# A change to a kernel

A Trainium2 kernel in raw Bass for eight cores. Each change is traced through the code before it is run; then its result is given, and at the end why.

## The inputs

From the reference program:

~~~python
D_MODEL = 1024
BATCH = 16
SEQ = 256
DEPTH = 1
DEC_BATCH = 8
DEC_SEQ = 1024
PAST_LEN = 512
GRID_W = 64
MIX_W = D_MODEL
RET_W = MIX_W // 2
RET_HEADS = 4
RET_HEAD_DIM = RET_W // RET_HEADS
SSD_W = MIX_W - RET_W
SSD_HEAD_DIM = 64
SSD_HEADS = SSD_W // SSD_HEAD_DIM
SSD_GROUPS = 2
SSD_STATE = 128
HEADS_PER_GROUP = SSD_HEADS // SSD_GROUPS
CONV_W = 5
CONV_CH = SSD_W + 2 * SSD_GROUPS * SSD_STATE
CHUNK = 64
D_FF = -(-8 * D_MODEL // (3 * 256)) * 256
ROPE_BASE = 10000.0
EPS = 1e-6
ALPHA = (2.0 * DEPTH) ** 0.25
BETA = (8.0 * DEPTH) ** -0.25
IN_SPLITS = (RET_W, 2 * RET_W, 3 * RET_W, 4 * RET_W, 4 * RET_W + SSD_W, 4 * RET_W + SSD_W + CONV_CH)
IN_COLS = 4 * RET_W + SSD_W + CONV_CH + SSD_HEADS
kernel_name = "hymba_retention_ssd_prefix_flow_step"
def setup_inputs(seed: int = 0) -> dict:
    key = jax.random.key(seed)
    ks = jax.random.split(key, 32)
    f32 = jnp.float32
    nrm = lambda k, shape, s: jax.random.normal(k, shape, f32) * s
    gamma0 = 1.0 - 2.0 ** (-5.0 - np.arange(RET_HEADS))
    logit0 = jnp.asarray(np.log(gamma0 / (1.0 - gamma0)), f32)
    dt_f = jnp.exp(jax.random.uniform(ks[12], (DEPTH, SSD_HEADS), f32, np.log(1e-3), np.log(1e-1)))
    dt_b = jnp.exp(jax.random.uniform(ks[13], (DEPTH, SSD_HEADS), f32, np.log(1e-3), np.log(1e-1)))
    inv_sp = lambda d: d + jnp.log(-jnp.expm1(-d))
    return {
        'x_prompt': nrm(ks[0], (BATCH, SEQ, D_MODEL), 1.0),
        'x_sample': nrm(ks[1], (DEC_BATCH, DEC_SEQ, D_MODEL), 1.0),
        'state_ret': nrm(ks[2], (DEC_BATCH, DEPTH, 2, RET_HEADS, RET_HEAD_DIM, RET_HEAD_DIM), 0.1),
        'state_ssd': nrm(ks[3], (DEC_BATCH, DEPTH, 2, SSD_HEADS, SSD_STATE, SSD_HEAD_DIM), 0.1),
        'c': nrm(ks[4], (DEC_BATCH, D_MODEL), 1.0),
        'c_ctx': nrm(ks[5], (D_MODEL,), 0.5),
        'w_in': nrm(ks[6], (DEPTH, D_MODEL, IN_COLS), D_MODEL ** -0.5),
        'ret_decay_fwd': logit0[None, :] + nrm(ks[7], (DEPTH, RET_HEADS), 0.05),
        'ret_decay_bwd': logit0[None, :] + nrm(ks[8], (DEPTH, RET_HEADS), 0.05),
        'conv_w': nrm(ks[9], (DEPTH, CONV_W, CONV_CH), CONV_W ** -0.5),
        'conv_b': nrm(ks[10], (DEPTH, CONV_CH), 0.02),
        'dt_bias_fwd': inv_sp(dt_f),
        'dt_bias_bwd': inv_sp(dt_b),
        'a_log_fwd': jnp.log(jax.random.uniform(ks[14], (DEPTH, SSD_HEADS), f32, 1.0, 16.0)),
        'a_log_bwd': jnp.log(jax.random.uniform(ks[15], (DEPTH, SSD_HEADS), f32, 1.0, 16.0)),
        'd_skip': 1.0 + nrm(ks[16], (DEPTH, SSD_HEADS), 0.1),
        'ssd_norm_w': 1.0 + nrm(ks[17], (DEPTH, SSD_W), 0.1),
        'w_out': nrm(ks[18], (DEPTH, MIX_W, D_MODEL), BETA * MIX_W ** -0.5),
        'ln1_g': 1.0 + nrm(ks[19], (DEPTH, D_MODEL), 0.05),
        'ln1_b': nrm(ks[20], (DEPTH, D_MODEL), 0.02),
        'w_gate': nrm(ks[21], (DEPTH, D_MODEL, D_FF), D_MODEL ** -0.5),
        'w_up': nrm(ks[22], (DEPTH, D_MODEL, D_FF), D_MODEL ** -0.5),
        'w_down': nrm(ks[23], (DEPTH, D_FF, D_MODEL), BETA * D_FF ** -0.5),
        'ln2_g': 1.0 + nrm(ks[24], (DEPTH, D_MODEL), 0.05),
        'ln2_b': nrm(ks[25], (DEPTH, D_MODEL), 0.02),
        'w_ada': nrm(ks[26], (DEPTH, D_MODEL, 6 * D_MODEL), 0.5 * D_MODEL ** -0.5),
        'b_ada': nrm(ks[27], (DEPTH, 6 * D_MODEL), 0.02),
    }
~~~

## The kernel

This version passes the check below. Parts that the changes do not touch are left out, as marked.

~~~python
import contextlib
import itertools
import math
import numpy as np
import concourse.bass as bass
import concourse.mybir as mybir
from concourse.bass_utils import run_bass_kernel_spmd
F32 = mybir.dt.float32
BF16 = mybir.dt.bfloat16
U8 = mybir.dt.uint8
AF = mybir.ActivationFunctionType
ALU = mybir.AluOpType
SZ = {F32: 4, BF16: 2}
D = 1024
NT = 1536
NTT = 12
INC = 3592
DFF = 2816
EPS = 1e-6
ALPHA = 2.0 ** 0.25
NEG = -32768.0
K = 1024
SEQS = [(0, 8), (8, 2), (10, 2)]
LSC = -0.5 * math.log(128.0)
CF_IDENT, CF_UTRI, CF_ONES, CF_DELTA, CF_POSF, CF_POSB, CF_TAIL, CF_COS, CF_SIN = 0, 128, 256, 384, 512, 640, 768, 772, 1796
CF_N = 2820
CB_IDENT, CB_ONES, CB_MF, CB_MB, CB_SELROW, CB_SELBIAS, CB_N = 0, 128, 256, 768, 1280, 3328, 5376
R_LN1G, R_LN1B, R_LN2G, R_LN2B, R_NW, R_CONVB, R_BADA, R_SMALL, R_N = 0, 1024, 2048, 3072, 4096, 4608, 5632, 11776, 11824
C_CVEC, C_BADA, C_CONVW, C_CONVB, C_LN1G, C_LN1B, C_N = 0, 16, 64, 104, 112, 120, 128
class Tally:
    def __init__(self, nc, stack, counted):
        self.nc, self.stack, self.counted = nc, stack, counted
        self.sems, self.count, self.told, self.bank, self.group = {}, {}, {}, {}, {}
    def sem(self, name):
        if name not in self.sems:
            self.sems[name] = self.stack.enter_context(self.nc.semaphore(name))
        return self.sems[name]
    def tick(self, name, *events, by=1):
        self.count[name] = self.count.get(name, 0) + by
        for event in events:
            assert event not in self.told, event
            self.told[event] = (name, self.count[name])
        return self.sem(name), by
    def on(self, *event):
        if self.counted is None:
            return self.sem("pe_done"), 1
        name, value = self.counted[event]
        return self.sem(name), value
    def now(self, name):
        return self.sem(name), self.count[name]
class Waits:
    def __init__(self, engine):
        self.engine, self.past = engine, {}
    def wait_ge(self, sem, value):
        if value > self.past.get(sem.name, 0):
            self.past[sem.name] = value
            self.engine.wait_ge(sem, value)
def _host_consts():
    p = np.arange(128)[:, None].astype(np.float64)
    cf = np.zeros((128, CF_N), np.float32)
    j = np.arange(128)[None, :]
    cf[:, CF_IDENT:CF_IDENT + 128] = (p == j)
# ... lines 63 to 71 left out
    t_col = (tt % 64).astype(np.float64)
    inv = 10000.0 ** (-np.arange(32, dtype=np.float64) / 32.0)
    ang = np.concatenate([t_row[:, None] * inv[None, :], t_col[:, None] * inv[None, :]], axis=-1)
    cos = np.cos(ang).T
    sin = np.sin(ang).T
    cf[:, CF_COS:CF_COS + 1024] = np.concatenate([cos, cos], 0)
    cf[:, CF_SIN:CF_SIN + 1024] = np.concatenate([-sin, sin], 0)
    cb = np.zeros((128, CB_N), np.float32)
    cb[:, CB_IDENT:CB_IDENT + 128] = (p == j)
    cb[:, CB_ONES:CB_ONES + 128] = 1.0
    mf = np.where(p <= j, 0.0, NEG)
    mb = np.where(p > j, 0.0, NEG)
    cb[:, CB_MF:CB_MF + 512] = np.tile(mf, (1, 4))
    cb[:, CB_MB:CB_MB + 512] = np.tile(mb, (1, 4))
    k = np.arange(128)
    selrow = np.zeros((128, 16, 128), np.float32)
    for hd in range(16):
        selrow[(k < 96) & (k % 32 == hd), hd, :] = 1.0
    cb[:, CB_SELROW:CB_SELROW + 2048] = selrow.reshape(128, 2048)
    selb = np.zeros((128, 2, 8, 128), np.float32)
    for d in range(2):
        for h in range(8):
            selb[(k < 96) & (k % 32 == 16 + d * 8 + h), d, h, :] = 1.0
    cb[:, CB_SELBIAS:CB_SELBIAS + 2048] = selb.reshape(128, 2048)
    return cf, cb
CTS = [4, 5, 6, 7, 0, 1, 2, 3]
TILES = [8, 9, 10, 11, 0, 1, 2, 3, 4, 5, 6, 7]
SSD_SEQ = [1, 2, 0]
BLOCKS = [(n, i) for n in range(3) for i in range(SEQS[SSD_SEQ[n]][1])]
BLK = [SEQS[SSD_SEQ[n]][0] + i for n, i in BLOCKS]
def conv_steps():
    for r in range(10):
        for ck in range(3):
            if r < 8:
                if ck == 0:
                    yield ("diag", r)
                yield ("proj", r, ck)
            if 1 <= r <= 8:
                yield ("conv", r - 1, ck)
# ... lines 111 to 242 left out
    before = None
# ... lines 244 to 277 left out
        before = t
# ... lines 279 to 305 left out
def mid_steps():
    yield from ssd_steps()
    yield from ret_steps()
def ffn_steps():
    for sl in range(2, 11):
        yield ("slot", sl)
        for ft in (2 * sl, 2 * sl + 1):
            for ck in range(3):
                yield ("ffn", ft, ck)
        if sl == 3:
            yield ("mod", 40)
            yield ("mod", 44)
            yield ("gatecols",)
        if sl == 4:
            yield ("gaterows", 1)
def write_program(counted):
    nc = bass.Bass("TRN2", target_bir_lowering=False)
    di = lambda name, shape: nc.dram_tensor(name, list(shape), F32, kind="ExternalInput").ap()
    do = lambda name, shape: nc.dram_tensor(name, list(shape), F32, kind="ExternalOutput").ap()
# ... lines 325 to 340 left out
    gscr_d = nc.dram_tensor("gscr", [4, 1024], F32, kind="Internal").ap()
# ... lines 342 to 344 left out
    T = Tally(nc, st, counted)
    tick, on = T.tick, T.on
    ARENA = 212800
    arena = nc.alloc_sbuf_tensor("arena", [128, ARENA], U8)
    psum = nc.alloc_psum_tensor("psum", [128, 4096], F32)
    def V(off, n, dt):
        off = int(off)
        assert off % 4 == 0 and off + n * SZ[dt] <= ARENA, (off, n)
        return arena[:, off:off + n * SZ[dt]].bitcast(dt)
    def PS(b, n=512, off=0):
        return psum[:, b * 512 + off:b * 512 + off + n]
    def in_bank(group, n=512, off=0):
        return PS(T.bank[group], n, off)
    def empty(*group):
        return ("emptied",) + group
    def bcast_row(off, n):
        return rows_d[0:1, off:off + n].partition_broadcast(128).rearrange("p a n -> p (a n)")
    def v4(a):
        return a.rearrange("p (h e) -> p h e", h=4)
    def bc4(a):
        return a.unsqueeze(2).to_broadcast([128, 4, 128])
    def v8(a):
        return a.rearrange("p (h e) -> p h e", h=8)
    def bc8(a):
        return a.unsqueeze(2).to_broadcast([128, 8, 64])
# ... lines 370 to 372 left out
    def small(n, dt=F32):
        a = V(place[0], n, dt)
        place[0] += (n * SZ[dt] + 3) // 4 * 4
        assert place[0] <= 5 * K, place[0]
        return a
# ... lines 378 to 393 left out
    BT = V(80 * K, 2 * NT, BF16).rearrange("p (g t) -> p g t", g=2)
    CT = V(86 * K, 2 * NT, BF16).rearrange("p (g t) -> p g t", g=2)
# ... lines 396 to 404 left out
    XW, XOFF = 1552, [2, 1030, 1290]
    diagw = V(104 * K, 5 * 5 * 128, BF16).rearrange("p (c j m) -> p c j m", c=5, j=5)
    xbcR = [V(116 * K + i * 3104, XW, BF16) for i in range(3)]
    xsT = [V(186 * K + i * 3 * K, NT, BF16) for i in range(2)]
    place[0] = 152 * K
    def table(n, dt=F32):
        a = V(place[0], n, dt)
        place[0] += n * SZ[dt]
        assert place[0] <= 177 * K
        return a.rearrange("p (b d) -> p b d", b=NTT)
    cstS = V(136 * K, 5120, BF16)
    EXPO = V(146 * K, 576, F32).rearrange("p (b d) -> p b d", b=NTT)
    rsT = V(146 * K + 2304, NT, BF16)
    X, AX, DT, LA, LNDT, CUM, TOT, UU, LL = [table(192) for _ in range(9)]
    RSRC, EXPIN, SPL3, R1, H1B = table(384), table(576), table(1152), table(384), table(384, BF16)
    MASK = [cstS[:, 0:512], cstS[:, 512:1024]]
    selrow = cstS[:, 1024:3072].rearrange("p (a m) -> p a m", a=16)
    selbias = cstS[:, 3072:5120].rearrange("p (d n) -> p d n", d=2)
    nwb = V(146 * K + 5376, 512, F32)
    WB = [[V(128 * K + i * 4 * K + d * 2 * K, 1024, BF16) for d in range(2)] for i in range(2)]
    dI = V(154 * K, 1024, BF16).rearrange("p (h m) -> p h m", h=8)
    xswB = [[V(156 * K + (d * 2 + i) * K, 512, BF16) for i in range(2)] for d in range(2)]
    Sst = [[V((160 + o) * K, 512, F32) for o in two] for two in ((4, 0), (4, 2), (0, 6))]
    SvF = [V(168 * K + i * K, 512, BF16) for i in range(2)]
    Rall = V(170 * K, 8 * 512, BF16).rearrange("p (b f) -> p b f", b=8)
    RallP = [V((205 + i) * K, 512, BF16) for i in range(2)]
    y1B = [V(178 * K + i * 2 * K, 512, F32) for i in range(2)]
    y2t = V(182 * K, 512, F32)
    y2bB = [V(184 * K + i * K, 512, BF16) for i in range(2)]
    ropeA = [V(186 * K + i * 4 * K, 512, F32) for i in range(2)]
    ropeB = [V(188 * K + i * 4 * K, 512, F32) for i in range(2)]
    rRall = V(128 * K, 8 * 512, BF16).rearrange("p (b f) -> p b f", b=8)
    rSB = {si: [V(o * K + d * 2 * K, 512, F32) for d in range(2)] for si, o in ((0, 136), (1, 170), (2, 158))}
# ... lines 438 to 453 left out
    RING = ["a0", "a8", "a4", "a12", "BC", "xs", "wz", "a24", "a28", "wv", "a32", "a36", "wq", "a16", "a20", "wk", "wg",
            "wo0", "wo1", "f0", "f1", "f2", "a40", "a44"] + ["f%d" % i for i in range(3, 11)] + ["d0", "d1", "d4", "d5"]
    slot = {w: i % 4 for i, w in enumerate(RING)}
    IN_COL = {"BC": 3072, "xs": 2560, "wz": 2048, "wv": 1024, "wq": 0, "wk": 512, "wg": 1536}
    def wview(w, k=8, n=512, off=0):
        return V(o_ring + slot[w] * SLOT + off, k * n, BF16).rearrange("p (k n) -> p k n", k=k)
    def wmod(ft0):
        return wview("a%d" % ft0)
    wBC, wxs, wz, wv, wq, wk, wg = wview("BC", n=520), wview("xs"), wview("wz"), wview("wv"), wview("wq"), wview("wk"), wview("wg")
    wo = [wview("wo0"), wview("wo1")]
    def wdown(ft):
        sl = ft // 4
        if sl in (2, 3):
            return V({2: 74 * K, 3: 92 * K}[sl], 4096, BF16).rearrange("p (k n) -> p k n", k=4)[:, ft % 4, :]
        return wview("d%d" % sl, 4 if sl < 5 else 2, 1024)[:, ft % 4, :]
    def projw(r):
        return (wBC, r) if r < 4 else (wxs, r - 4)
    def xcols(xb, ck, shift=0):
        if ck < 2:
            return xb[:, XOFF[0] + ck * 512 + shift:XOFF[0] + (ck + 1) * 512 + shift]
        return xb[:, XOFF[1] + shift:XOFF[1] + 520 + shift].rearrange("p (s t) -> p s t", s=2)[:, :, 0:256]
    def by_seq(a, ck):
        return a if ck < 2 else a.rearrange("p (s t) -> p s t", s=2)
    def conv_out(ct):
        return xsT[ct % 2] if ct < 4 else BT[:, ct - 4, :] if ct < 6 else CT[:, ct - 6, :]
# ... lines 479 to 484 left out
    def kblk(b):
        return kT[:, b // 4, :, (b % 4) * 128:(b % 4) * 128 + 128]
    def oT(kt, t):
        if kt < 4:
            return gT[:, t // 4, kt, (t % 4) * 128:(t % 4) * 128 + 128]
        return oTs[:, t, (kt - 4) * 128:(kt - 3) * 128]
    def ends(si, i):
        big = SEQS[si][1] == 8
        return big or i > 0, big or i < SEQS[si][1] - 1
    def Rv(n, i):
        return Rall[:, i, :] if n == 2 else RallP[n]
    def rRv(si, i):
        return rRall[:, {0: i, 1: 0, 2: 1}[si], :]
# ... lines 498 to 501 left out
    def changes(d, si, i):
        big, last = SEQS[si][1] == 8, SEQS[si][1] - 1
        if d:
            return (i > 0 or not big), (not big and i == last)
        return (i < last or not big), (not big and i == 0)
# ... lines 507 to 524 left out
    def tensor(pe):
        w = Waits(pe)
        turn = {}
        def take(ring, *group):
            n = turn.get(ring, 0)
            turn[ring] = n + 1
            b = ring[n % len(ring)]
            if b in T.group:
                w.wait_ge(*on(*empty(*T.group[b])))
            T.group[b], T.bank[group] = group, b
            return b
        def full(b):
            return tick("pe_done", T.group[b])
        def fm(b, wv, j, ck, src):
            for kt in range(8):
                ins = pe.matmul(PS(b), lhsT=wv[:, kt, j * 128:(j + 1) * 128], rhs=src[:, kt, ck * 512:(ck + 1) * 512],
                                start=kt == 0, stop=kt == 7)
            ins.then_inc(*full(b))
        def tm(b, wv, t):
            for kt in range(8):
                ins = pe.matmul(PS(b), lhsT=hT[:, kt, t * 128:(t + 1) * 128], rhs=wv[:, kt, 0:512], start=kt == 0, stop=kt == 7)
            ins.then_inc(*full(b))
        def turned(b, j, src):
            return pe.matmul(PS(b, 128, j * 128), lhsT=src, rhs=ident_b[:], start=True, stop=True)
        def mod(ft0, ring):
            w.wait_ge(*on("ring", "a%d" % ft0))
            b = take(ring, "mod", ft0)
            for j in range(4):
                for kt in range(8):
                    ins = pe.matmul(PS(b, 2, j * 2), lhsT=wmod(ft0)[:, kt, j * 128:(j + 1) * 128], rhs=scv3[:, kt, :],
                                    start=kt == 0, stop=kt == 7)
            ins.then_inc(*full(b))
        LOW, HIGH = (0, 1, 2, 3), (4, 5, 6, 7)
# ... lines 558 to 577 left out
        for kind, *a in conv_steps():
            if kind == "proj":
                r, ck = a
                wv, j = projw(r)
                if r == 0:
                    w.wait_ge(*on("ring", "BC"))
                    w.wait_ge(*on("h_act", ck, 6))
                    w.wait_ge(*on("h_dve", ck, 7))
                if r == 4:
                    w.wait_ge(*on("ring", "xs"))
# ... lines 588 to 626 left out
        def state_sum(b, xw, blk):
            for g in range(2):
                ins = pe.matmul(PS(b, 256, g * 256), lhsT=B_tm[:, blk, g * 128:(g + 1) * 128], rhs=xw[:, g * 256:(g + 1) * 256],
                                start=True, stop=True)
            ins.then_inc(*full(b))
        def cross(b, tok, state):
            for g in range(2):
                ins = pe.matmul(PS(b, 256, g * 256), lhsT=CT[:, g, tok:tok + 128], rhs=state[:, g * 256:(g + 1) * 256],
                                start=True, stop=True)
            ins.then_inc(*full(b))
        def key_ready(blk):
            for j in range(4):
                w.wait_ge(*(on("k_act", j, 2) if blk >= 8 else on("rope", "k", j, blk // 4)))
        def query_ready(blk):
            for j in range(4):
                w.wait_ge(*(on("q_act", j, 2) if blk >= 8 else on("rope", "q", j, blk // 4)))
        def ffn(ft, ck, ring):
            sl, jt = ft // 2, ft % 2
            w.wait_ge(*on("h2_act", ck, 6))
            w.wait_ge(*on("h2_dve", ck, 7))
            w.wait_ge(*on("ring", "f%d" % sl))
            fm(take(ring, "gate", ft, ck), wview("f%d" % sl, 8, 256), jt, ck, h2T)
            w.wait_ge(*on("ringu", "f%d" % sl))
            fm(take(ring, "up", ft, ck), wview("f%d" % sl, 8, 256, 4096), jt, ck, h2T)
        for kind, *a in mid_steps():
# ... lines 652 to 660 left out
            if kind == "mod":
                mod(a[0], RING3)
            if kind == "rst":
                w.wait_ge(*on("split"))
                for ck in range(3):
                    b = take((6, 7), "rsT", ck)
                    for j in range(4):
                        ins = pe.transpose(out=PS(b, 128, j * 128)[0:96, :], in_=SPL3[:, ck * 4 + j, :], identity=ident_f)
                    ins.then_inc(*full(b))
            if kind == "decay":
                s, d = a
                tok = BLK[s] * 128
                w.wait_ge(*on("conv_act", 3, 2))
                w.wait_ge(*on("rsT", "sb", 2))
                w.wait_ge(*on("cstS"))
                w.wait_ge(*on("constb"))
                for half in range(2):
                    b = take((3, 4), "decay", s, d, half)
                    pe.matmul(PS(b), lhsT=ident_b[:], rhs=MASK[d], start=True, stop=False)
                    pe.matmul(PS(b), lhsT=rsT[0:96, tok:tok + 128], rhs=selbias[0:96, d, half * 512:(half + 1) * 512],
                              start=False, stop=False)
                    for h in range(4):
                        ins = pe.matmul(PS(b, 128, h * 128), lhsT=selrow[0:96, d * 8 + half * 4 + h, :], rhs=rsT[0:96, tok:tok + 128],
                                        start=False, stop=h == 3)
                    ins.then_inc(*full(b))
            if kind == "scores":
                s = a[0]
                tok = BLK[s] * 128
                b = take((5,), "scores", s)
                for g in range(2):
                    ins = pe.matmul(PS(b, 128, g * 128), lhsT=BT[:, g, tok:tok + 128], rhs=CT[:, g, tok:tok + 128],
                                    start=True, stop=True)
                ins.then_inc(*full(b))
            if kind == "back":
                n, i = a
                if changes(1, SSD_SEQ[n], i)[0]:
                    w.wait_ge(*on("B_tm", 1, 2))
                    w.wait_ge(*on("xw", 1, n, i))
                    state_sum(take(RING3, "stB", n, i), xswB[1][xw_turn[(1, n, i)]], SEQS[SSD_SEQ[n]][0] + i)
            if kind == "cross":
# ... lines 701 to 703 left out
                if has_f:
                    w.wait_ge(*on("sv", s))
                    cross(take((6,), "crossF", s), BLK[s] * 128, SvF[s % 2])
                if has_b:
                    w.wait_ge(*on("Rv", n, i))
                    cross(take((7,), "crossB", s), BLK[s] * 128, Rv(n, i))
            if kind == "ysum":
                s = a[0]
                blk = BLK[s]
                Pm = WB[s % 2][0].rearrange("p (h t) -> p h t", h=8)
                w.wait_ge(*on("xs_tm", 7, 2))
# ... lines 715 to 717 left out
                for h in range(8):
                    pe.matmul(PS(b, 64, h * 64), lhsT=Pm[:, h, :], rhs=xs_tm[:, blk, h * 64:(h + 1) * 64], start=True, stop=False)
                    ins = pe.matmul(PS(b, 64, h * 64), lhsT=dI[:, h, :], rhs=xs_tm[:, blk, h * 64:(h + 1) * 64], start=False, stop=True)
                ins.then_inc(*full(b))
# ... lines 722 to 740 left out
            if kind == "gaterows":
                w.wait_ge(*on("gcm", 0))
                b = take(RING3, "gaterows", 0)
                pe.transpose(out=PS(b, 128)[0:16, :], in_=gcm[:, 0:16], identity=ident_f).then_inc(*full(b))
            if kind == "rkey" and changes(*a)[0]:
                blk = SEQS[a[1]][0] + a[2]
# ... lines 747 to 794 left out
            if kind == "rnorm":
                si, i = a
                w.wait_ge(*on("sq", si, i))
                b = take(RING3, "rnorm", si, i)
                pe.matmul(PS(b), lhsT=ones_b[:], rhs=sqB[ret_turn[(si, i)] % 2][:], start=True, stop=True).then_inc(*full(b))
            if kind == "wout":
                t, half = a
                w.wait_ge(*on("ring", "wo%d" % half))
                w.wait_ge(*on("oTs", BLK.index(t)))
                si = 0 if t < 8 else 1 if t < 10 else 2
                w.wait_ge(*on("gv", si, t - SEQS[si][0]))
# ... lines 806 to 818 left out
        ALL = (0, 1, 2, 3, 4, 5, 6, 7)
        for kind, *a in ffn_steps():
# ... lines 821 to 824 left out
            if kind == "gaterows":
                w.wait_ge(*on("gcm", 1))
                b = take(ALL, "gaterows", 1)
                pe.transpose(out=PS(b, 128)[0:16, :], in_=gcm[:, 0:16], identity=ident_f).then_inc(*full(b))
        for n, t in enumerate(TILES):
            bs = [take(ALL, "down", t, half) for half in range(2)]
# ... lines 831 to 844 left out
    def scalar(act):
        w = Waits(act)
        def did(*events):
            return tick("act_done", *events)
        def previous():
            return T.now("act_done")
        def copy(out, in_):
            return act.activation(out=out, in_=in_, func=AF.Copy)
        def square(after, t, half, junk):
            hs = slice(half * 512, (half + 1) * 512)
            w.wait_ge(*on(after, t, half))
            act.activation(out=junk[:, hs], in_=x1[t][:, hs], func=AF.Square, accum_out=s2B[t % 2][:, half:half + 1]
                           ).then_inc(*did((after + "sq", t, half)))
        def rstd(after, t, what):
            q = t % 2
            w.wait_ge(*on(after, t))
            act.activation(out=rstdL[q][:, 0:1], in_=vB[q][:, 0:1], func=AF.Ln, bias=epsb[:, 0:1], scale=-1.0).then_inc(*did())
            w.wait_ge(*previous())
            act.activation(out=rstdL[q][:, 0:1], in_=rstdL[q][:, 0:1], func=AF.Exp, scale=-0.5).then_inc(*did((what, t)))
        def silu(ft, ck):
            m = ffn_turn[(ft, ck)]
            if m >= 2:
                w.wait_ge(*on("aT", *ffn_at[m - 2]))
            w.wait_ge(*on("gate", ft, ck))
            act.activation(out=sg[m % 2][:], in_=in_bank(("gate", ft, ck)), func=AF.Silu).then_inc(*did(("sg", ft, ck), empty("gate", ft, ck)))
# ... lines 870 to 883 left out
        for kt in (0, 2, 4, 6):
# ... lines 885 to 887 left out
            act.activation(out=hT[:, kt, 0:512], in_=xTf[:, kt, :], func=AF.Identity, bias=sh1[:, kt, 0:1],
                           scale=sc1p3[:, kt, 0:1]).then_inc(*did(("h_act", 0, kt)))
        for ck in (1, 2):
            cond = ck // 2
            for kt in (0, 2, 4, 6):
                w.wait_ge(*on("xT", ck, kt))
                act.activation(out=hT[:, kt, ck * 512:(ck + 1) * 512], in_=in_bank(("xT", ck, kt)), func=AF.Identity,
                               bias=sh1[:, kt, cond:cond + 1], scale=sc1p3[:, kt, cond:cond + 1]
                               ).then_inc(*did(("h_act", ck, kt), empty("xT", ck, kt)))
        for kind, *a in conv_steps():
            if kind == "proj" and a[1] == 1:
# ... lines 899 to 927 left out
        for kind, *a in mid_steps():
            if kind == "rst":
                w.wait_ge(*on("EXPIN"))
                w.wait_ge(*on("h_dve", 0, 5))
                act.activation(out=EXPO, in_=EXPIN, func=AF.Exp).then_inc(*did(("EXPO",)))
            if kind == "rowtab":
# ... lines 934 to 951 left out
            if kind == "decay":
# ... lines 953 to 955 left out
                for half in range(2):
                    w.wait_ge(*on("decay", s, d, half))
                    act.activation(out=WB[s % 2][d][:, half * 512:(half + 1) * 512], in_=in_bank(("decay", s, d, half)), func=AF.Exp
                                   ).then_inc(*did(("Wexp", s, d, half), empty("decay", s, d, half)))
            if kind == "bsave":
                n, i = a
                si = SSD_SEQ[n]
                if ends(si, i)[1]:
                    w.wait_ge(*on("rsT", 2))
                    w.wait_ge(*(on("s0s", 1) if (n, i) == (2, 7) else on("SB", n, i + 1)))
                    copy(Rv(n, i), Sst[n][1][:]).then_inc(*did(("Rv", n, i)))
# ... lines 967 to 985 left out
            if kind == "turn":
                s = a[0]
                w.wait_ge(*on("turn", s))
                copy(oTs[:, BLK[s], :], in_bank(("turn", s))).then_inc(*did(("oTs", s), empty("turn", s)))
            if kind == "k" and a[1] == 2:
                j = a[0]
# ... lines 992 to 1055 left out
    def vector(dve):
        w = Waits(dve)
        def did(*events):
            return tick("dve_done", *events)
        def previous():
            return T.now("dve_done")
        def tt(out, in0, in1, op):
            return dve.tensor_tensor(out=out, in0=in0, in1=in1, op=op)
        def ts(out, in0, s1, op0, s2=None, op1=None):
            if op1 is None:
                return dve.tensor_scalar(out=out, in0=in0, scalar1=s1, scalar2=None, op0=op0)
            return dve.tensor_scalar(out=out, in0=in0, scalar1=s1, scalar2=s2, op0=op0, op1=op1)
        def stt(out, in0, scalar, in1, op0, op1, **kw):
            return dve.scalar_tensor_tensor(out=out, in0=in0, scalar=scalar, in1=in1, op0=op0, op1=op1, **kw)
        def modulate(dst, group, scale, bias, event):
            w.wait_ge(*on(*group))
            ts(dst, in_bank(group), scale, ALU.mult, bias, ALU.add).then_inc(*did(event, empty(*group)))
        def mod(ft0):
            w.wait_ge(*on("mod", ft0))
            tt(modT[:, ft0 * 2:(ft0 + 4) * 2].rearrange("p (f c) -> p f c", c=2),
               in_bank(("mod", ft0), 8).rearrange("p (f c) -> p f c", c=2),
               cols[:, C_BADA + ft0:C_BADA + ft0 + 4].unsqueeze(2).to_broadcast([128, 4, 2]), ALU.add
               ).then_inc(*did(("modT", ft0), empty("mod", ft0)))
        def diag(r):
            for jj in (0, 2, 4):
                ct = CTS[r]
                ins = ts(diagw[:, r % 5][:, jj, :], ident_f[:], cols[:, C_CONVW + ct * 5 + jj:C_CONVW + ct * 5 + jj + 1], ALU.mult)
                ins.then_inc(*did(*([("diag_dve", r)] if jj == 4 else [])))
# ... lines 1084 to 1106 left out
        for ft0 in (0, 8, 4, 12):
# ... lines 1108 to 1111 left out
            if ft0 in (8, 12):
                w.wait_ge(*previous())
                for kt in ((1, 3) if ft0 == 8 else (5, 7)):
                    w.wait_ge(*on("xTf", kt))
                    ts(hT[:, kt, 0:512], xTf[:, kt, :], sc1p3[:, kt, 0:1], ALU.mult, sh1[:, kt, 0:1], ALU.add).then_inc(*did(("h_dve", 0, kt)))
        for ck in (1, 2):
            cond = ck // 2
            for kt in (1, 3, 5, 7):
                modulate(hT[:, kt, ck * 512:(ck + 1) * 512], ("xT", ck, kt), sc1p3[:, kt, cond:cond + 1], sh1[:, kt, cond:cond + 1],
                         ("h_dve", ck, kt))
        w.wait_ge(*on("xT", 2, 7))
        for kind, *a in conv_steps():
# ... lines 1124 to 1132 left out
            if kind == "xtr" and a[0] >= 4:
                r, ck = a
                w.wait_ge(*on("xtr", r, ck))
                dve.tensor_copy(out=xs_tm[:, ck * 4:ck * 4 + 4, CTS[r] * 128:(CTS[r] + 1) * 128],
                                in_=in_bank(("xtr", r, ck)).rearrange("p (t c) -> p t c", t=4)
                                ).then_inc(*did(("xs_tm", r, ck), empty("xtr", r, ck)))
            if kind == "dt":
                w.wait_ge(*on("dt"))
                dve.tensor_copy(out=dtraw[:], in_=in_bank(("dt",), 96)).then_inc(*did(empty("dt")))
                w.wait_ge(*previous())
                w.wait_ge(*on("h_act", 0, 6))
                tt(X.rearrange("p b (d h) -> p b d h", d=2), dtr3.unsqueeze(2).to_broadcast([128, NTT, 2, 8]),
                   smalls[:, 0:16].rearrange("p (d h) -> p d h", d=2).unsqueeze(1).to_broadcast([128, NTT, 2, 8]), ALU.add
                   ).then_inc(*did(("X",)))
            if kind == "tab2":
                w.wait_ge(*on("AX"))
                ts(UU, AX, 1.0, ALU.add).then_inc(*did(("UU",)))
            if kind == "tab3":
                w.wait_ge(*on("LL"))
                ts(UU, UU, -1.0, ALU.add, 1e-30, ALU.max).then_inc(*did())
                w.wait_ge(*previous())
                dve.reciprocal(out=UU, in_=UU).then_inc(*did())
                w.wait_ge(*previous())
                tt(LL, LL, UU, ALU.mult).then_inc(*did())
                ts(X, X, 0.0, ALU.max).then_inc(*did(("Xpos",)))
                w.wait_ge(*previous())
                tt(AX, AX, LL, ALU.mult).then_inc(*did())
                w.wait_ge(*previous())
                tt(DT, X, AX, ALU.add).then_inc(*did())
                w.wait_ge(*previous())
                ts(DT, DT, 1e-30, ALU.max).then_inc(*did(("DT",)))
# ... lines 1164 to 1211 left out
        def key(d, si, i):
            kw = kwB[d][kw_turn[(d, si, i)]]
            before = kw_before[(d, si, i)]
            if before:
                w.wait_ge(*on(*before))
            w.wait_ge(*on("tailw"))
            w.wait_ge(*on("rkey", d, si, i))
            tt(v4(kw[:]), v4(in_bank(("rkey", d, si, i))), bc4(tailw[:, d * 4:d * 4 + 4]), ALU.mult
               ).then_inc(*did(("kw", d, si, i), empty("rkey", d, si, i)))
        def state(d, si, i):
            S = rSB[si][d]
            w.wait_ge(*on("rstate", d, si, i))
            if changes(d, si, i)[1]:
                dve.tensor_copy(out=S[:], in_=in_bank(("rstate", d, si, i))).then_inc(*did(("rS", d, si, i), empty("rstate", d, si, i)))
            else:
                w.wait_ge(*on("rSdec", d, si, i))
                tt(S[:], S[:], in_bank(("rstate", d, si, i)), ALU.add).then_inc(*did(("rS", d, si, i), empty("rstate", d, si, i)))
        def residual(group, t, half, gate, after):
            u = x1[t]
            hs = slice(half * 512, (half + 1) * 512)
            b = in_bank((group, t, half))
            w.wait_ge(*on(group, t, half))
            tt(b, b, gate[:, hs], ALU.mult).then_inc(*did())
            w.wait_ge(*previous())
            stt(u[:, hs], u[:, hs], ALPHA, b, ALU.mult, ALU.add, accum_out=s1B[t % 2][:, half:half + 1]
                ).then_inc(*did((after, t, half), empty(group, t, half)))
        def variance(after, t, what):
            q = t % 2
            w.wait_ge(*on(after, t, 1))
            ts(mB[q][:, 0:1], s1B[q][:, 0:1], s1B[q][:, 1:2], ALU.add, 1.0 / 1024.0, ALU.mult).then_inc(*did())
            w.wait_ge(*on(after + "sq", t, 1))
            ts(qB[q][:, 0:1], s2B[q][:, 0:1], s2B[q][:, 1:2], ALU.add, 1.0 / 1024.0, ALU.mult).then_inc(*did())
            w.wait_ge(*previous())
            stt(vB[q][:, 0:1], mB[q][:, 0:1], mB[q][:, 0:1], qB[q][:, 0:1], ALU.mult, ALU.subtract).then_inc(*did((what, t)))
        def gated(ft, ck):
            m = ffn_turn[(ft, ck)]
            for si in (1, 2):
                for d in range(2):
                    w.wait_ge(*on("oret", si, d))
            w.wait_ge(*on("sg", ft, ck))
            w.wait_ge(*on("up", ft, ck))
            tt(aT[ft][:, ck * 512:(ck + 1) * 512], sg[m % 2][:], in_bank(("up", ft, ck)), ALU.mult
               ).then_inc(*did(("aT", ft, ck), empty("up", ft, ck)))
        def gate_columns(which, ft0):
            if which == 1:
                w.wait_ge(*on("gaterows", 0))
            w.wait_ge(*on("modT", ft0))
            w.wait_ge(*on("modT", ft0 + 4))
            dve.tensor_copy(out=gcm[:].rearrange("p (c f) -> p c f", c=2), in_=modT[:, ft0 * 2:ft0 * 2 + 16].rearrange("p (f c) -> p c f", c=2)
                            ).then_inc(*did(("gcm", which)))
        def gate_rows(which):
            if which == 1:
                w.wait_ge(*on("gscr", 0))
            w.wait_ge(*on("gaterows", which))
            dve.tensor_copy(out=gst[0:16, :], in_=in_bank(("gaterows", which), 128)[0:16, :]
                            ).then_inc(*did(("gst", which), empty("gaterows", which)))
        for kind, *a in mid_steps():
            if kind == "rst":
                for ck in range(3):
                    w.wait_ge(*on("rsT", ck))
                    w.wait_ge(*on("h_act", 0, 4))
                    dve.tensor_copy(out=rsT[0:96, ck * 512:(ck + 1) * 512], in_=in_bank(("rsT", ck))[0:96, :]
                                    ).then_inc(*did(("rsT", "sb", ck), empty("rsT", ck)))
                w.wait_ge(*on("rsT", 2))
                w.wait_ge(*on("EXPO"))
                for h in range(8):
# ... lines 1278 to 1302 left out
            if kind == "weigh":
                s = a[0]
                W = WB[s % 2]
# ... lines 1306 to 1312 left out
            if kind == "back" and changes(1, SSD_SEQ[a[0]], a[1])[0]:
                n, i = a
                S = Sst[n][1]
# ... lines 1316 to 1344 left out
            if kind == "state" and changes(0, SSD_SEQ[BLOCKS[a[0]][0]], BLOCKS[a[0]][1])[0]:
                s = a[0]
                n, i = BLOCKS[s]
                S = Sst[n][0]
# ... lines 1349 to 1439 left out
    def gpsimd(pool):
        w = Waits(pool)
        def did(*events):
            return tick("pool_done", *events)
        def tt(out, in0, in1, op):
            return pool.tensor_tensor(out=out, in0=in0, in1=in1, op=op)
        def load(name, src, k=8, n=512):
            pool.dma_start(out=wview(name, k, n), in_=src.rearrange("(k p) n -> p k n", p=128)
                           ).then_inc(*tick("ring%d" % slot[name], ("ring", name), by=16))
        def load_ada(ft0):
            load("a%d" % ft0, w_ada_d[:, ft0 * 128:ft0 * 128 + 512])
        def load_in(name, n=512):
            load(name, w_in_d[:, IN_COL[name]:IN_COL[name] + n], n=n)
        def load_ffn(sl):
            name = "f%d" % sl
            c0 = sl * 256
            load(name, w_gate_d[:, c0:c0 + 256], n=256)
            pool.dma_start(out=wview(name, 8, 256, 4096), in_=w_up_d[:, c0:c0 + 256].rearrange("(k p) n -> p k n", p=128)
                           ).then_inc(*tick("ringu%d" % slot[name], ("ringu", name), by=16))
        def load_down(sl):
            nft = 4 if sl < 5 else 2
            src = w_down_d[sl * 512:sl * 512 + nft * 128, :]
            if sl in (2, 3):
                pool.dma_start(out=V({2: 74 * K, 3: 92 * K}[sl], 4096, BF16).rearrange("p (k n) -> p k n", k=4),
                               in_=src.rearrange("(k p) n -> p k n", p=128)).then_inc(*tick("wd%d" % sl, ("wd", sl), by=16))
            else:
                load("d%d" % sl, src, nft, 1024)
        def diag(r):
            for jj in (1, 3):
                ct = CTS[r]
                ins = pool.tensor_scalar(out=diagw[:, r % 5][:, jj, :], in0=ident_f[:],
                                         scalar1=cols[:, C_CONVW + ct * 5 + jj:C_CONVW + ct * 5 + jj + 1], scalar2=None, op0=ALU.mult)
                ins.then_inc(*did(*([("diag_pool", r)] if jj == 3 else [])))
        for ft0 in (0, 8, 4, 12):
            load_ada(ft0)
        pool.dma_start(out=V(1536, 256, BF16), in_=cb_d[:, 0:256]).then_inc(*tick("constb", ("constb",), by=16))
        for r in range(3):
            for c0, c1 in ((0, 2), (1026, 1030), (1286, 1290), (1546, 1548)):
                ins = pool.memset(xbcR[r][:, c0:c1], 0.0)
                ins.then_inc(*did(*([("pads", r)] if c0 == 1546 else [])))
        w.wait_ge(*on("mod", 0))
# ... lines 1481 to 1483 left out
        w.wait_ge(*on("mod", 4))
        load_in("wz")
        w.wait_ge(*on("mod", 12))
        load_ada(24)
        w.wait_ge(*on("xT", 2, 7))
        w.wait_ge(*on("consts"))
        w.wait_ge(*on("cols"))
        for kind, *a in conv_steps():
            if kind == "diag":
                if a[0] >= 5:
                    w.wait_ge(*on("conv", a[0] - 5, 2))
                diag(a[0])
            if kind == "conv" and a == [0, 0]:
                w.wait_ge(*on("h_act", 0, 0))
                w.wait_ge(*on("h_dve", 0, 1))
                pool.dma_start(out=cstS[:], in_=cb_d[:, CB_MF:CB_MF + 5120]).then_inc(*tick("cstS", ("cstS",), by=16))
            if kind == "conv" and a == [4, 0]:
                w.wait_ge(*on("proj", 3, 2))
                w.wait_ge(*on("dt"))
                load_ada(28)
        w.wait_ge(*on("proj", 7, 2))
        load_in("wv")
        def tail(d, n, i, blk):
            before = xw_before[(d, n, i)]
            if before:
                w.wait_ge(*on(*before))
            w.wait_ge(*on("xs_tm", 7, 2))
            w.wait_ge(*on("rsT", 2))
            w.wait_ge(*on("EXPO"))
            tt(v8(xswB[d][xw_turn[(d, n, i)]][:]), v8(xs_tm[:, blk, :]), bc8(EXPO[:, blk, 16 + d * 8:24 + d * 8]), ALU.mult
               ).then_inc(*did(("xw", d, n, i)))
        def decay(d, n, blk, event):
            S = Sst[n][d]
            tt(v8(S[:]), v8(S[:]), bc8(EXPO[:, blk, 32 + d * 8:40 + d * 8]), ALU.mult).then_inc(*did(event))
        def rope(kind, j, ck, dst):
            m = rope_turn[(kind, j, ck)]
            w.wait_ge(*on("turned", kind, j, ck))
            tt(dst, ropeA[m % 2][:], ropeB[m % 2][:], ALU.add).then_inc(*did(("rope", kind, j, ck)))
        for kind, *a in mid_steps():
            if kind == "decay" and a == [1, 0]:
                w.wait_ge(*on("z", 7))
                load_ada(32)
# ... lines 1526 to 1568 left out
            if kind == "ysum":
                s = a[0]
                w.wait_ge(*on("y1", s))
                w.wait_ge(*on("z_act", BLK[s]))
                tt(y1B[s % 2][:], y1B[s % 2][:], z_tm[:, BLK[s], :], ALU.mult).then_inc(*did(("yz", s)))
            if kind == "k" and a[1] < 2:
                rope("k", *a, kT[:, a[1], a[0], :])
            if (kind == "rkey" and a[0] == 1 or kind == "rsave") and changes(int(kind == "rkey"), *a[-2:]) == (True, False):
# ... lines 1577 to 1583 left out
                S = rSB[si][d]
# ... lines 1585 to 1603 left out
        def ln1(t):
            w.wait_ge(*on("lng1"))
            w.wait_ge(*on("lnb1"))
            w.wait_ge(*on("h2t", t // 4, 7))
            w.wait_ge(*on("x1n", t))
            tt(x1[t][:], x1[t][:], lng1[:], ALU.mult).then_inc(*did(("x1g", t)))
            w.wait_ge(*on("x1g", t))
            tt(x1[t][:], x1[t][:], lnb1[:], ALU.add).then_inc(*did(("x1a", t)))
# ... lines 1612 to 1637 left out
    def sync(sp):
        w = Waits(sp)
        def x_load(ck, half):
            t0 = ck * 4 + half * 2
            sp.dma_start(out=V(62 * K + t0 * 4 * K, 2048, F32).rearrange("p (j f) -> p j f", j=2),
                         in_=x_d[t0 * 128:(t0 + 2) * 128, :].rearrange("(j p) f -> p j f", p=128)
                         ).then_inc(*tick("x_%d" % (ck * 2 + half), ("x", ck * 2 + half), by=16))
        sp.dma_start(out=cols[:], in_=cols_d[:, :]).then_inc(*tick("cols", ("cols",), by=16))
        sp.dma_start(out=V(0, 384, F32), in_=cf_d[:, 0:384]).then_inc(*tick("consts", ("consts",), by=16))
        sp.dma_start(out=smalls[:], in_=bcast_row(R_SMALL, 48)).then_inc(*tick("smalls", ("smalls",), by=16))
        sp.dma_start(out=tailpos[:], in_=cf_d[:, CF_TAIL:CF_TAIL + 2]).then_inc(*tick("tailpos", ("tailpos",), by=16))
        x_load(0, 0)
        x_load(0, 1)
        w.wait_ge(*on("ring", "a4"))
        x_load(1, 0)
        x_load(1, 1)
        w.wait_ge(*on("ring", "a12"))
        x_load(2, 0)
        x_load(2, 1)
        w.wait_ge(*on("conv", 4, 2))
        sp.dma_start(out=cos_t, in_=cf_d[:, CF_COS:CF_COS + 1024]).then_inc(*tick("cos", ("cos",), by=16))
        sp.dma_start(out=sin_t, in_=cf_d[:, CF_SIN:CF_SIN + 1024]).then_inc(*tick("sin", ("sin",), by=16))
        w.wait_ge(*on("xtr", 7, 2))
        sp.dma_start(out=tpos, in_=cf_d[:, CF_DELTA:CF_DELTA + 384]).then_inc(*tick("tpos", ("tpos",), by=16))
        def state_out(n, d, event):
            si = SSD_SEQ[n]
            w.wait_ge(*on(*event))
            sp.dma_start(out=ossd_d[si - 1, d].rearrange("h n e -> n h e"), in_=Sst[n][d].rearrange("p (h e) -> p h e", h=8)
                         ).then_inc(*tick("ossd%d%d" % (n, d), ("ossd", n, d), by=16))
        w.wait_ge(*on("rsT", "sb", 2))
        w.wait_ge(*on("EXPO"))
        sp.dma_start(out=Sst[2][1][:], in_=sssd_d[:, 512:1024]).then_inc(*tick("s0s1", ("s0s", 1), by=16))
        sp.dma_start(out=nwb[:], in_=bcast_row(R_NW, 512)).then_inc(*tick("nwb", ("nwb",), by=16))
        state_out(0, 1, ("SB", 0, 0))
        state_out(1, 1, ("SB", 1, 0))
        w.wait_ge(*on("ossd", 0, 1))
        sp.dma_start(out=Sst[2][0][:], in_=sssd_d[:, 0:512]).then_inc(*tick("s0s0", ("s0s", 0), by=16))
        state_out(0, 0, ("SF", 1))
        state_out(1, 0, ("SF", 3))
        def gate_rows(which):
            w.wait_ge(*on("gst", which))
            sp.dma_start(out=gscr_d[which * 2:which * 2 + 2, :].rearrange("c (f p) -> (c f) p", p=128), in_=gst[0:16, :]
                         ).then_inc(*tick("gscr", ("gscr", which), by=16))
        def gate_bcast(which, dsts, name):
            w.wait_ge(*on("gscr", which))
            for c in range(2):
                sp.dma_start(out=dsts[c], in_=gscr_d[which * 2 + c:which * 2 + c + 1, :].partition_broadcast(128).rearrange("p a n -> p (a n)")
                             ).then_inc(*tick("%s_%d" % (name, c), (name, c), by=16))
        def x_again(t):
            sp.dma_start(out=x1[t][:], in_=x_t[t]).then_inc(*tick("x1_%d" % t, ("x1", t), by=16))
        def ret_out(si, d, event):
            w.wait_ge(*on(*event))
            sp.dma_start(out=oret_d[si - 1, d].rearrange("h p e -> p h e"), in_=v4(rSB[si][d][:])
                         ).then_inc(*tick("oret%d%d" % (si, d), ("oret", si, d), by=16))
        w.wait_ge(*on("ysum", 11))
        sp.dma_start(out=rSB[0][1][:], in_=sret_d[:, 512:1024]).then_inc(*tick("s0r1", ("s0r", 1), by=16))
        sp.dma_start(out=rSB[0][0][:], in_=sret_d[:, 0:512]).then_inc(*tick("s0r0", ("s0r", 0), by=16))
        w.wait_ge(*on("y2b", 11))
        x_again(8)
# ... lines 1697 to 1721 left out
        w.wait_ge(*on("wout", 11, 1))
        sp.dma_start(out=lng1[:], in_=bcast_row(R_LN1G, 1024)).then_inc(*tick("lng1", ("lng1",), by=16))
        sp.dma_start(out=lnb1[:], in_=bcast_row(R_LN1B, 1024)).then_inc(*tick("lnb1", ("lnb1",), by=16))
        gate_rows(1)
        w.wait_ge(*on("up", 21, 2))
        gate_bcast(1, gate2, "gate2")
        sp.dma_start(out=lng2[:], in_=bcast_row(R_LN2G, 1024)).then_inc(*tick("lng2", ("lng2",), by=16))
        sp.dma_start(out=lnb2[:], in_=bcast_row(R_LN2B, 1024)).then_inc(*tick("lnb2", ("lnb2",), by=16))
        for n, t in enumerate(TILES):
            if n < NTT - 1:
                w.wait_ge(*on("y", t, 1))
                sp.dma_start(out=y_t[t], in_=x1[t][:]).then_inc(*tick("y%d" % t, ("yout", t), by=16))
            else:
                for half in range(2):
                    hs = slice(half * 512, (half + 1) * 512)
                    w.wait_ge(*on("y", t, half))
                    sp.dma_start(out=y_t[t][:, hs], in_=x1[t][:, hs]).then_inc(*tick("ylast%d" % half, ("ylast", half), by=16))
        for n, d in ((0, 0), (0, 1), (1, 0), (1, 1)):
            w.wait_ge(*on("ossd", n, d))
# ... lines 1741 to 1752 left out
def build():
    _, told = write_program(None)
    nc, again = write_program(told)
    assert again == told
    return nc
_CACHE = {}
def _prep_inputs(inp):
    f = lambda a: np.ascontiguousarray(np.asarray(a, dtype=np.float32))
    cf, cb = _host_consts()
    rows = np.zeros((1, R_N), np.float32)
# ... lines 1763 to 1803 left out
def kernel(**inputs):
    if "nc" not in _CACHE:
        _CACHE["nc"] = build()
    nc = _CACHE["nc"]
    maps = _prep_inputs(inputs)
    res = run_bass_kernel_spmd(nc, maps, core_ids=list(range(8)))
    r = res.results
    y_s = np.stack([r[i]["y"][:1024] for i in range(8)], 0)
    y_p = np.concatenate([r[i]["y"][1024:].reshape(2, 256, 1024) for i in range(8)], 0)
    nret = np.concatenate([r[i]["oret"] for i in range(8)], 0)[:, None]
    nssd = np.concatenate([r[i]["ossd"] for i in range(8)], 0)[:, None]
    return (y_p.astype(np.float32), y_s.astype(np.float32), nret.astype(np.float32), nssd.astype(np.float32))
~~~

## The check

Each version is built for the chip and then run in the instruction-level simulator with its race detector on. The run must end, and the outputs must be finite and agree with the reference within bounds. A version can fail by a data race, a semaphore race, a deadlock, NaN or inf, wrong values, a read of memory that it has not written, or a refusal by the build. The simulator fills memory that was never written with NaN and refuses most reads of bytes that still belong to an earlier tile. The race detector takes semaphore waits and drains, with what follows from them, as order. Queue order serves between TensorE's matmuls and transposes, except in the row-tile case below; on another engine it does not order a compute instruction's write after an earlier compute instruction's read, whatever the distance. It also counts as data races, when nothing orders them, two engines on one PSUM bank and 32-partition quadrant, reads included; two matmuls from different row tiles of one tiling mode into one bank and quadrant; and two Pool instructions in which different Q7 cores both read or both write the same 16 partitions, the cores being counted from each operand's start partition. A wait on an engine's compute instruction covers its earlier compute instructions. Most reads of SBUF or PSUM bytes last written under another tensor's name are refused, padding included.

## Change 1, to the kernel above

~~~diff
--- before.py
+++ after.py
@@ -24,7 +24,7 @@
 LSC = -0.5 * math.log(128.0)
 CF_IDENT, CF_UTRI, CF_ONES, CF_DELTA, CF_POSF, CF_POSB, CF_TAIL, CF_COS, CF_SIN = 0, 128, 256, 384, 512, 640, 768, 772, 1796
 CF_N = 2820
-CB_IDENT, CB_ONES, CB_MF, CB_MB, CB_SELROW, CB_SELBIAS, CB_N = 0, 128, 256, 768, 1280, 3328, 5376
+CB_IDENT, CB_ONES, CB_MF, CB_MB, CB_SEL, CB_N = 0, 128, 256, 768, 1280, 5376
 R_LN1G, R_LN1B, R_LN2G, R_LN2B, R_NW, R_CONVB, R_BADA, R_SMALL, R_N = 0, 1024, 2048, 3072, 4096, 4608, 5632, 11776, 11824
 C_CVEC, C_BADA, C_CONVW, C_CONVB, C_LN1G, C_LN1B, C_N = 0, 16, 64, 104, 112, 120, 128
 class Tally:
@@ -84,15 +84,12 @@
     cb[:, CB_MF:CB_MF + 512] = np.tile(mf, (1, 4))
     cb[:, CB_MB:CB_MB + 512] = np.tile(mb, (1, 4))
     k = np.arange(128)
-    selrow = np.zeros((128, 16, 128), np.float32)
-    for hd in range(16):
-        selrow[(k < 96) & (k % 32 == hd), hd, :] = 1.0
-    cb[:, CB_SELROW:CB_SELROW + 2048] = selrow.reshape(128, 2048)
     selb = np.zeros((128, 2, 8, 128), np.float32)
     for d in range(2):
         for h in range(8):
             selb[(k < 96) & (k % 32 == 16 + d * 8 + h), d, h, :] = 1.0
-    cb[:, CB_SELBIAS:CB_SELBIAS + 2048] = selb.reshape(128, 2048)
+    for i in range(2):
+        cb[:, CB_SEL + i * 2048:CB_SEL + (i + 1) * 2048] = selb.reshape(128, 2048)
     return cf, cb
 CTS = [4, 5, 6, 7, 0, 1, 2, 3]
 TILES = [8, 9, 10, 11, 0, 1, 2, 3, 4, 5, 6, 7]
@@ -418,8 +415,7 @@
     X, AX, DT, LA, LNDT, CUM, TOT, UU, LL = [table(192) for _ in range(9)]
     RSRC, EXPIN, SPL3, R1, H1B = table(384), table(576), table(1152), table(384), table(384, BF16)
     MASK = [cstS[:, 0:512], cstS[:, 512:1024]]
-    selrow = cstS[:, 1024:3072].rearrange("p (a m) -> p a m", a=16)
-    selbias = cstS[:, 3072:5120].rearrange("p (d n) -> p d n", d=2)
+    expoR = [cstS[:, 1024 + i * 2048:3072 + i * 2048].rearrange("p (d n) -> p d n", d=2) for i in range(2)]
     nwb = V(146 * K + 5376, 512, F32)
     WB = [[V(128 * K + i * 4 * K + d * 2 * K, 1024, BF16) for d in range(2)] for i in range(2)]
     dI = V(154 * K, 1024, BF16).rearrange("p (h m) -> p h m", h=8)
@@ -673,15 +669,14 @@
                 w.wait_ge(*on("conv_act", 3, 2))
                 w.wait_ge(*on("rsT", "sb", 2))
                 w.wait_ge(*on("cstS"))
+                w.wait_ge(*on("rsT_ones"))
                 w.wait_ge(*on("constb"))
+                w.wait_ge(*on("rows", s))
                 for half in range(2):
                     b = take((3, 4), "decay", s, d, half)
                     pe.matmul(PS(b), lhsT=ident_b[:], rhs=MASK[d], start=True, stop=False)
-                    pe.matmul(PS(b), lhsT=rsT[0:96, tok:tok + 128], rhs=selbias[0:96, d, half * 512:(half + 1) * 512],
-                              start=False, stop=False)
-                    for h in range(4):
-                        ins = pe.matmul(PS(b, 128, h * 128), lhsT=selrow[0:96, d * 8 + half * 4 + h, :], rhs=rsT[0:96, tok:tok + 128],
-                                        start=False, stop=h == 3)
+                    ins = pe.matmul(PS(b), lhsT=rsT[0:99, tok:tok + 128], rhs=expoR[s % 2][0:99, d, half * 512:(half + 1) * 512],
+                                    start=False, stop=True)
                     ins.then_inc(*full(b))
             if kind == "scores":
                 s = a[0]
@@ -1145,6 +1140,8 @@
                    smalls[:, 0:16].rearrange("p (d h) -> p d h", d=2).unsqueeze(1).to_broadcast([128, NTT, 2, 8]), ALU.add
                    ).then_inc(*did(("X",)))
             if kind == "tab2":
+                w.wait_ge(*on("h_act", 0, 6))
+                dve.memset(rsT[96:99, :], 1.0).then_inc(*did(("rsT_ones",)))
                 w.wait_ge(*on("AX"))
                 ts(UU, AX, 1.0, ALU.add).then_inc(*did(("UU",)))
             if kind == "tab3":
@@ -1664,7 +1661,19 @@
             w.wait_ge(*on(*event))
             sp.dma_start(out=ossd_d[si - 1, d].rearrange("h n e -> n h e"), in_=Sst[n][d].rearrange("p (h e) -> p h e", h=8)
                          ).then_inc(*tick("ossd%d%d" % (n, d), ("ossd", n, d), by=16))
+        def rows(s):
+            tok = BLK[s] * 128
+            if s >= 2:
+                w.wait_ge(*on("decay", s - 2, 1, 1))
+            w.wait_ge(*on("cstS"))
+            w.wait_ge(*on("rsT", "sb", 2))
+            for part in range(3):
+                sp.dma_start(out=cstS[96 + part:97 + part, 1024 + s % 2 * 2048:3072 + s % 2 * 2048].rearrange("p (r t) -> p r t", r=16),
+                             in_=rsT[part * 32:part * 32 + 16, tok:tok + 128]
+                             ).then_inc(*tick("rows%d" % (s % 2), *([("rows", s)] if part == 2 else []), by=16))
         w.wait_ge(*on("rsT", "sb", 2))
+        rows(0)
+        rows(1)
         w.wait_ge(*on("EXPO"))
         sp.dma_start(out=Sst[2][1][:], in_=sssd_d[:, 512:1024]).then_inc(*tick("s0s1", ("s0s", 1), by=16))
         sp.dma_start(out=nwb[:], in_=bcast_row(R_NW, 512)).then_inc(*tick("nwb", ("nwb",), by=16))
@@ -1672,8 +1681,14 @@
         state_out(1, 1, ("SB", 1, 0))
         w.wait_ge(*on("ossd", 0, 1))
         sp.dma_start(out=Sst[2][0][:], in_=sssd_d[:, 0:512]).then_inc(*tick("s0s0", ("s0s", 0), by=16))
+        rows(2)
+        rows(3)
         state_out(0, 0, ("SF", 1))
+        rows(4)
+        rows(5)
         state_out(1, 0, ("SF", 3))
+        for s in range(6, 12):
+            rows(s)
         def gate_rows(which):
             w.wait_ge(*on("gst", which))
             sp.dma_start(out=gscr_d[which * 2:which * 2 + 2, :].rearrange("c (f p) -> (c f) p", p=128), in_=gst[0:16, :]
~~~

### Trace

1. The hunks in order.
 - Constants: `CB_SELROW`, `CB_SELBIAS` become `CB_SEL`; `CB_N` stays 5376.
 - Host: the `selrow` block goes; `selb` is stored twice, at 1280 and 3328.
 - Views: `selrow`, `selbias` become `expoR[0..1]` over `cstS` columns 1024:3072 and 3072:5120.
 - PE `decay`: two waits added, `rsT_ones` and `("rows", s)`; five matmuls per half become one with K=99; banks 3 and 4 remain.
 - DVE `tab2`: a wait on `h_act 0 6` and a memset of `rsT[96:99, :]`.
 - SP: `rows(s)`, three DMAs on semaphore `rows0` or `rows1`, placed at five points.

2. Is the arithmetic the same? Previously out[m, h, t] was mask, plus the sum over k<96 of `rsT[k, m]` selected by k%32 = 16+d*8+h, plus the sum over k selected by k%32 = d*8+h of `rsT[k, t]`. Now rows 0..95 of `expoR` are `selb`, giving the first sum. Rows 96..98 receive `rsT[part*32 + r, tok + t]` at column r*128+t, and the stationary rows 96..98 are ones. With r = d*8+h, the column is d*1024 + h*128 + t, which is what `"p (d n) -> p d n"` with `half*512` picks. For d=1, half=1, h=5: r=13, column 1664 = 1024+512+128. Three parts at partitions 0, 32, 64 match the former k%32 grouping. One and bf16 multiply without loss into fp32 PSUM. The values agree up to addition order.

3. PSUM flags: the mask matmul has `start=True, stop=False` over 512 columns, the second `start=False, stop=True` over the same 512. The Trainium skill's PSUM page says a matmul without the first flag adds where the bit is set; the mask set it everywhere. One group per bank, so no other group's bits are cleared.

4. Are all 99 rows written? `rsT[0:96]` comes from the three DVE copies, and `on("rsT", "sb", 2)` covers them. `rsT[96:99]` comes from the memset, covered by `on("rsT_ones")`. `expoR` rows 0..95 come from the `cstS` load; rows 96..98 get zeros from it first (`k < 96`), then the row DMAs. `rows` waits `on("cstS")`, so the load cannot land on top of them. Rows 99..127 of `rsT` stay unread. All is written before the first read.

5. The memset moves a write of the `rsT` range, bytes 148.25K to 151.25K, earlier than before. What lay there? The waits of the passing code (`cstS` on `h_act 0 0` and `h_dve 0 1`, X on `h_act 0 6`) fit `xTf` starting at 142K, which puts kt=3 and kt=4 in this range; its definition is left out. kt=4 is read by ACT, and `on("h_act", 0, 6)` follows it. kt=3 is read by DVE itself, where queue order would not suffice for a write after a read. The `dt` branch has `w.wait_ge(*previous())` after the `dtraw` copy, long after those modulations; X then feeds ACT's AX, on which `tab2` waits, so `dt` comes first. That wait closes the DVE side. Another tenant in unseen lines cannot be excluded.

6. Is the memset legal? VectorE, SBUF, start partition 96, three partitions, 1536 bf16, element-aligned. It has no input, so no quadrant mismatch arises. The later copies write partitions 0..95 only.

7. The row DMA: destination `cstS[96+part:97+part, ...]` viewed as [1, 16, 128], source [16, 128], both bf16 with 2048 elements. No cast, so SP is allowed. On the destination only dim 0 steps partitions; r and t stay in one row, as the DMA page requires. The slowest non-size-1 dims are 16 and 16. Does the builder accept a leading 1 against a two-dimensional source? The element sequence matches, but the Trainium skill does not say what shape test applies. This remains a residual risk.

8. Semaphore counts. rows(0) adds 3×16 to `rows0`; the event has value 48. rows(2) reaches 96, rows(10) reaches 288. In-flight DMAs on one semaphore can mislead a partial wait, but PE waits for the full 48, which needs all three complete. Can rows(2) contribute to the wait for 48? It first waits `on("decay", 0, 1, 1)`, a PE matmul issued after PE passed the 48 wait. That orders the two. For the middle trip, rows(6) waits decay(4,1,1), and PE had met 144 beforehand.

9. Overwriting. rows(2) writes columns 1024:3072 read by decay(0, ·). Waiting on decay(0,1,1) covers all earlier PE instructions. If d=0 were issued after d=1 for the same s it would be exposed; `ssd_steps` is left out, while pool's `a == [1, 0]` only shows (s, d) order. `MASK` is columns 0:1024 and is untouched. rows(3) uses the other buffer.

10. Later reuse: `rSB[0]` at 136K..140K overlaps `expoR[0]`. SP loads it after `on("ysum", 11)`. PE's decay(11) waited rows(11), and decay(10) waited rows(10); ysum(11) consumes the exponentials and is later on PE. The last row writes, and the DMA reads of `rsT`, are therefore behind any wait that formerly covered PE's decay.

11. Deadlock on SP. rows(2) sits behind SB(0,0), SB(1,0) and `ossd 0 1`. PE's decay(2) now needs those. If backward steps of n=1 came after decay(2) in PE order, this would lock; that order is left out. What is printed fits backward scans running first: `RallP` is saved separately per short sequence, and both outputs precede the `s0s0` load. rows(4) sits behind SF(1), needing state(1) before decay(4). rows(6) sits behind SF(3), before decay(6). `WB[s % 2]` allows only two blocks of lookahead, so ACT's decay(4) follows use of block 2, which agrees with state(1) being past. In reverse, state_out(0,0) now follows decay(1,1,1), which needs only rows(1). After rows(11), SP next waits for ysum 11, so nothing earlier is starved. No cycle appears in the printed lines.

12. K=99 against K=96: both span the four 32-row groups or three of them from partition 0, on one PE queue in the same bank after the mask with K=128. These start at one row position, so they are not different row tiles of one tiling mode. Both operands start at partition 0.

13. Weighing. No certain fault was found. The riskiest new access is rewriting `cstS[96:99]` under PE reads; `on("decay", s - 2, 1, 1)` and `on("rows", s)` close it. The remaining doubts include the destination's extra unit dimension and the unseen position of the backward steps relative to decay(2). The forecast is that the version passes.

Verdict before the run: it passes the check (chance of passing: 70 in 100).

### Result

The version passed the check.

## Why change 1 passed

A near version failed with a data race:

~~~text
RaceCondition: Serialization hazard (Pool instruction with Q7 core 6 writing SBUF partitions 96-111 then Pool instruction with Q7 core 0 writing SBUF partitions 96-111): the earlier instruction is Pool instruction #29 and engine Pool is only synchronized with Pool instructions through #4 when the current instruction issues; two Q7 cores both reading, or both writing, the same 16 SBUF partitions at the same time can corrupt data and hang the Pool engine (seen on trn2 hardware). Make the Pool engine wait for the earlier instruction's completion before it issues the current one.
Earlier instruction:
[cut]
~~~

From that version to this one:

~~~diff
--- before.py
+++ after.py
@@ -1141,4 +1141,6 @@
                    ).then_inc(*did(("X",)))
             if kind == "tab2":
+                w.wait_ge(*on("h_act", 0, 6))
+                dve.memset(rsT[96:99, :], 1.0).then_inc(*did(("rsT_ones",)))
                 w.wait_ge(*on("AX"))
                 ts(UU, AX, 1.0, ALU.add).then_inc(*did(("UU",)))
@@ -1492,7 +1494,4 @@
                 w.wait_ge(*on("h_act", 0, 0))
                 w.wait_ge(*on("h_dve", 0, 1))
-                w.wait_ge(*on("h_act", 0, 6))
-                w.wait_ge(*on("h_dve", 0, 7))
-                pool.memset(rsT[96:99, :], 1.0).then_inc(*did(("rsT_ones",)))
                 pool.dma_start(out=cstS[:], in_=cb_d[:, CB_MF:CB_MF + 5120]).then_inc(*tick("cstS", ("cstS",), by=16))
             if kind == "conv" and a == [4, 0]:
~~~

The place that could break most easily is the write of the ones rows. `rsT[96:99, :]` starts at partition 96, and `dve.memset(rsT[96:99, :], 1.0)` puts it on the Vector engine.

In the near version the same fill was `pool.memset(rsT[96:99, :], 1.0)`. Q7 cores are counted from the operand's start partition, so core 0 writes 96-111 there. An earlier Pool instruction starting at partition 0 has core 6 on those partitions. The message names that pair, with #29 earlier and Pool synchronised only through #4. The message is cut before it shows what #29 is; both the `diag` writes and the pad memsets are earlier Pool writes that start at partition 0. The `h_act` and `h_dve` waits beside the fill cover ACT and DVE, not Pool's own earlier writes. The deciding rule comes from the message, and the hazard is real on trn2.

On DVE there are no Q7 cores, so the rule does not apply. `on("h_act", 0, 6)` orders the fill after ACT's reads of `xTf`. `on("rsT_ones")` orders it before the PE reads.

The rewriting of `cstS[96:99]` is kept right by `on("decay", s - 2, 1, 1)` and `on("rows", s)`.

The trace in hindsight. The forecast was right. Steps 4, 5 and 6 decided it for the fill: writer, order and legality on VectorE. Step 6 never asked what the same start partition would mean on Pool, which is the fault that the near version shows. Step 13 ranked the `cstS[96:99]` rewrite as riskiest instead.

Step 1 is false in "placed at five points": the `rows` calls stand at four, namely 0 and 1, 2 and 3, 4 and 5, then the loop from 6 to 11.

Step 5 (place of `xTf`, ACT's AX), step 9 (order of d) and step 11 (backward steps, WB lookahead) rested on left-out lines. The pass settles for the simulator the destination's unit dimension in step 7 and the order doubts in steps 9 and 11.

To carry over. When a small fill starting at a partition other than 0 is added, check which engine issues it: on Pool, count the Q7 cores from that start partition and look for a wait on earlier Pool writes to the same 16 partitions. On another engine, check the waits for the old readers and the new reader.
